# A change to a kernel

A Trainium2 kernel in raw Bass. Each change is traced through the code before it is run; then its result is given, and at the end why.

## The inputs

From the reference program:

~~~python
D_MODEL = 1024
BATCH = 1
SEQ = 1024
DEPTH = 2
GRID_W = 64
CTX_LEN = 256
N_EVEN = (DEPTH + 1) // 2
N_ODD = DEPTH // 2
MOD_CHUNKS = 6
EPS = 1e-6
CHUNK = 128
GMLP_GROUP_W = 128
D_GMLP = D_MODEL // 2
GMLP_GROUPS = D_GMLP // GMLP_GROUP_W
FOURIER_GROUP_W = 128
D_FOURIER = D_MODEL // 2
FOURIER_GROUPS = D_FOURIER // FOURIER_GROUP_W
EVEN_IN = 2 * D_GMLP + D_FOURIER
EVEN_MIX = D_GMLP + D_FOURIER
HEAD_DIM = 64
N_HEADS = (D_MODEL // 2) // HEAD_DIM
N_KV_HEADS = 2
Q_PER_KV = N_HEADS // N_KV_HEADS
WINDOW = 128
ATT_BLOCK = 128
AXIS_DIM = HEAD_DIM // 2
ROPE_BASE = 10000.0
D_CONV = D_MODEL // 2
CONV_WIDTH = 3
Q_W = N_HEADS * HEAD_DIM
KV_W = N_KV_HEADS * HEAD_DIM
ODD_SPLITS = (Q_W, Q_W + KV_W, Q_W + 2 * KV_W, Q_W + 2 * KV_W + D_CONV, Q_W + 2 * KV_W + 2 * D_CONV)
ODD_IN = Q_W + 2 * KV_W + 3 * D_CONV
ODD_MIX = Q_W + D_CONV
N_EXPERTS = 64
TOP_K = 6
D_EXPERT = 256
D_SHARED = 256
ROUTED_SCALE = 2.5
EXPERT_BLOCK = 128
_drawn_inputs = setup_inputs
def setup_inputs(seed: int = 0) -> dict:
    key = jax.random.key(seed)
    k = jax.random.split(key, 26)
    d = D_MODEL
    def nrm(kk, shape, scale):
        return jax.random.normal(kk, shape, jnp.float32) * scale
    return {
        "x": nrm(k[0], (BATCH, SEQ, d), 1.0),
        "c": nrm(k[1], (BATCH, d), 1.0),
        "ctx": nrm(k[2], (BATCH, CTX_LEN, d), 1.0),
        "c_ctx": nrm(k[3], (d,), 1.0),
        "ada_w": nrm(k[4], (DEPTH, d, MOD_CHUNKS * d), 0.01),
        "ada_b": nrm(k[5], (DEPTH, MOD_CHUNKS * d), 0.02),
        "norm1_g": 1.0 + nrm(k[6], (DEPTH, d), 0.02),
        "norm2_g": 1.0 + nrm(k[7], (DEPTH, d), 0.02),
        "ev_w_in": nrm(k[8], (N_EVEN, d, EVEN_IN), d ** -0.5),
        "ev_w_s": nrm(k[9], (N_EVEN, GMLP_GROUPS, CHUNK, CHUNK), CHUNK ** -0.5),
        "ev_b_s": 1.0 + nrm(k[10], (N_EVEN, GMLP_GROUPS, CHUNK), 0.02),
        "ev_w_out": nrm(k[11], (N_EVEN, EVEN_MIX, d), EVEN_MIX ** -0.5),
        "od_w_in": nrm(k[12], (N_ODD, d, ODD_IN), d ** -0.5),
        "od_q_norm_g": 1.0 + nrm(k[13], (N_ODD, HEAD_DIM), 0.02),
        "od_k_norm_g": 1.0 + nrm(k[14], (N_ODD, HEAD_DIM), 0.02),
        "od_sink": nrm(k[15], (N_ODD, N_HEADS), 0.5),
        "od_conv_w": nrm(k[16], (N_ODD, CONV_WIDTH, D_CONV), CONV_WIDTH ** -0.5),
        "od_w_out": nrm(k[17], (N_ODD, ODD_MIX, d), ODD_MIX ** -0.5),
        "router_w": nrm(k[18], (DEPTH, d, N_EXPERTS), d ** -0.5),
        "router_b": nrm(k[19], (DEPTH, N_EXPERTS), 0.01),
        "exp_w_gate": nrm(k[20], (DEPTH, N_EXPERTS, d, D_EXPERT), d ** -0.5),
        "exp_w_up": nrm(k[21], (DEPTH, N_EXPERTS, d, D_EXPERT), d ** -0.5),
        "exp_w_down": nrm(k[22], (DEPTH, N_EXPERTS, D_EXPERT, d), D_EXPERT ** -0.5),
        "sh_w_gate": nrm(k[23], (DEPTH, d, D_SHARED), d ** -0.5),
        "sh_w_up": nrm(k[24], (DEPTH, d, D_SHARED), d ** -0.5),
        "sh_w_down": nrm(k[25], (DEPTH, D_SHARED, d), D_SHARED ** -0.5),
    }
def setup_inputs(seed=0):
    import zlib
    import numpy as np
    out = dict(_drawn_inputs(seed))
    spreads = {}
    factors = {'ctx': 4.28,
     'c_ctx': 2.861,
     'norm1_g': 3.633,
     'ev_b_s': 5.468,
     'od_q_norm_g': 49.982,
     'od_k_norm_g': 48.606,
     'od_sink': 8.0,
     'norm2_g': 3.302}
    for name, (base, spread) in spreads.items():
        noise = np.random.default_rng([zlib.crc32(name.encode()), seed]).standard_normal(out[name].shape)
        drawn = base * np.exp(spread * noise) if base else spread * noise
        out[name] = __import__('jax').numpy.asarray(drawn.astype(out[name].dtype))
    for name, factor in factors.items():
        out[name] = (out[name] * factor).astype(out[name].dtype)
    return out
~~~

## The kernel

This version passes the check below. Parts that the changes do not touch are left out, as marked.

~~~python
from contextlib import ExitStack
import numpy as np
import concourse.bass as bass
from concourse import mybir
F32, BF16, I32, U32 = mybir.dt.float32, mybir.dt.bfloat16, mybir.dt.int32, mybir.dt.uint32
ALU = mybir.AluOpType
ACT = mybir.ActivationFunctionType
AX = mybir.AxisListType
ds = bass.ds
P = 128
D = 1024
KT = D // P
SEQ, CTX = 1024, 256
LT, CT = SEQ // P, CTX // P
NT = LT + CT
TOK = SEQ + CTX
# ... lines 17 to 19 left out
HEADS, KVH, DH = 8, 2, 64
QW, KVW = HEADS * DH, KVH * DH
ODD_IN = QW + 2 * KVW + 3 * HALF
ROPE = DH // 4
NE, TOPK, DE = 64, 6, 256
SCALE_ROUTED = 2.5
MOD = 6 * D
BANK = 512
# ... lines 28 to 36 left out
RING = 4
W_COLS = 20480
class Machine:
    def __init__(self, nc, ctx, io):
        self.nc, self.ctx, self.io, self.sems = nc, ctx, io, {}
        def sb(name, shape, dt=F32):
            return ctx.enter_context(nc.sbuf_tensor(name, shape, dt))
        self.ht = sb("ht", [P, KT * TOK])
        self.arena = sb("arena", [P, W_COLS + KT * TOK])
        self.w = self.arena[:, 0:W_COLS]
        self.mx = self.arena[:, W_COLS:W_COLS + KT * TOK]
        self.bc = sb("bc", [P, 4 * D])
        self.gt = sb("gt", [P, 2 * D])
        self.st = sb("st", [P, 2 * D])
        self.kv = sb("kv", [P, NT * 2 * KVW])
        self.ident = sb("ident", [P, P])
        self.ones = sb("ones", [P, P], BF16)
        self.before = sb("before", [P, P], BF16)
# ... lines 55 to 61 stand in the diff
        self.slots = sb("slots", [P, TABLE, 2], I32)
        self.index = self.kv[:, NT * NE:NT * NE + 4].bitcast(I32)
        self.regs = self.kv[0:1, 1024:1024 + 3 * P].bitcast(I32)
        self.ps = ctx.enter_context(nc.psum_tensor("ps", [P, 8 * BANK], F32))
        def dram(name, shape, dt=F32):
            return nc.dram_tensor(name, shape, dt).ap()
        self.modrow = dram("modrow", [2, 2, MOD])
        self.xres = dram("xres", [TOK, D])
        self.h2 = dram("h2", [TOK + P, D])
# ... lines 71 to 73 left out
        self.stage_done = self.sem("stage_done")
    def sem(self, name):
        if name not in self.sems:
            self.sems[name] = self.ctx.enter_context(self.nc.semaphore(name))
        return self.sems[name]
    def bank(self, n, cols=BANK):
        return self.ps[:, n * BANK:n * BANK + cols]
# ... lines 81 to 83 left out
def wait_some(eng, sem, value):
    if not (isinstance(value, int) and value == 0):
        eng.wait_ge(sem, value)
def settle(eng, sem):
    eng.sem_inc(sem)
def bcast(row, parts=P):
    return row.partition_broadcast(parts)
def along(ap, axis, shape):
    return ap.unsqueeze(axis).broadcast_to(shape)
class Stage:
    def __init__(self, m):
        self.m, self.nc = m, m.nc
        self.mine = []
    def signals(self, stage, names):
        return [self.own(f"{stage}_{name}") for name in names.split()]
    def own(self, name):
        self.mine.append(self.m.sem(name))
        return self.mine[-1]
    def sync(self, sp):
        pass
    def pool(self, pool):
        pass
# ... lines 106 to 111 left out
class Setup(Stage):
    def __init__(self, m):
        super().__init__(m)
        self.made, self.loaded, self.stored = self.signals("setup", "made loaded stored")
    def sync(self, sp):
        m, io = self.m, self.m.io
        sp.dma_start(m.st[:, 0:KT], io["c"].rearrange("o (p k) -> (o p) k", k=KT)).then_inc(self.loaded, 16)
        sp.dma_start(m.st[:, KT:2 * KT], io["c_ctx"].rearrange("(p k) -> p k", k=KT)).then_inc(self.loaded, 16)
        sp.wait_ge(self.made, 1)
        sp.dma_start(m.h2[DUMMY:DUMMY + P, :], m.bc[:, 0:D]).then_inc(self.stored, 16)
        sp.dma_start(m.y[DUMMY:DUMMY + P, :], m.bc[:, 0:D]).then_inc(self.stored, 16)
        sp.wait_ge(self.stored, 32)
# ... lines 124 to 135 stand in the diff
        g.memset(m.band[:, :], 0.0)
        g.iota(m.iota_e[:, :], [[1, NE]], base=0, channel_multiplier=0, allow_small_or_imprecise_dtypes=True)
        g.iota(m.iota_blk[:, :], [[0, 1]], base=0, channel_multiplier=P, allow_small_or_imprecise_dtypes=True)
        pool.drain()
        g.affine_select(out=m.ident[:, :], in_=m.ident[:, :], compare_op=ALU.not_equal, fill=1.0, base=0,
                        pattern=[[-1, P]], channel_multiplier=1)
        g.affine_select(out=m.before[:, :], in_=m.before[:, :], compare_op=ALU.is_gt, fill=0.0, base=0,
                        pattern=[[1, P]], channel_multiplier=-1)
        g.affine_select(out=m.band[:, 0:P], in_=m.band[:, 0:P], compare_op=ALU.is_ge, fill=MASKED, base=0,
                        pattern=[[1, P]], channel_multiplier=-1)
# ... lines 146 to 204 stand in the diff
        self.wl = self.own(f"in_w")
        if layer == 0:
            self.win, self.cols, self.tiles = EVEN_IN, [(HALF, HALF)], range(NT)
        else:
            self.win, self.cols, self.tiles = ODD_IN, [(0, QW), (QW, 2 * KVW)], range(NT)
    def weights(self):
        return self.m.w[:, 0:KT * self.win].rearrange("p (k n) -> p k n", k=KT)
    def parts(self, t):
        return self.cols if self.layer == 0 or t < LT else self.cols[1:]
# ... lines 214 to 223 left out
    def sync(self, sp):
        m, io, L = self.m, self.m.io, self.layer
        win = io["ev_w_in" if L == 0 else "od_w_in"][0].rearrange("(p k) n -> p k n", k=KT)
        for i, (row, seg) in enumerate(((0, 1), (0, 0), (1, 1), (1, 0))):
            sp.dma_start(m.bc[:, i * D:(i + 1) * D],
                         bcast(m.modrow[L, row, seg * D:(seg + 1) * D])).then_inc(self.mods, 16)
# ... lines 230 to 261 left out
    def act(self, act):
        m, a = self.m, self.nc.scalar
        for t in range(NT + 2):
# ... lines 265 to 278 left out
            if t >= 2:
                u = t - 2
                act.wait_ge(self.rows, u + 1)
                for i in range(2 - len(self.parts(u)), 2):
                    part = self.cols[i] if len(self.cols) == 2 else self.cols[0]
# ... lines 284 to 320 left out
        m, te = self.m, self.nc.tensor
# ... lines 322 to 345 left out
        last = te.transpose(m.ps[:, bank * BANK + k * P:bank * BANK + (k + 1) * P], by_slab[:, k, :], m.ident[:, :])
    return last
TOKEN_CHUNKS = [(0, 512), (512, 512), (1024, 256)]
class EvenProjections(Stage):
    def __init__(self, m):
        super().__init__(m)
        self.ws, self.wst, self.wst_sb, self.gelu_v, self.stats = self.signals("ev", "ws wst wst_sb gelu_v stats")
        self.std, self.vn, self.product, self.done, self.spatial = self.signals("ev", "std vn product done spatial")
        self.gated, self.bias = self.signals("ev", "gated bias")
    def sync(self, sp):
        m, io = self.m, self.m.io
# ... lines 357 to 368 left out
        m, te = self.m, self.nc.tensor
# ... lines 370 to 394 left out
        for q, (_, slab, c0, n) in enumerate(self.chunks()):
# ... lines 396 to 405 left out
    def dve(self, dve):
# ... lines 407 to 422 left out
        for i in range(G):
            part = self.v_rows()[:, i * P:(i + 1) * P]
# ... lines 425 to 428 left out
        bias = m.st[:, 0:512].rearrange("p (g n) -> p g n", g=4)
# ... lines 430 to 436 left out
class Fourier(Stage):
    H = SEQ // 2
    def __init__(self, m):
        super().__init__(m)
        self.tables, self.channel, self.spread_a, self.spread_d, self.cosine = self.signals("fft", "tables channel spread_a spread_d cosine")
        self.sine, self.sin_sb, self.folded, self.ctx_sum, self.ctx_out = self.signals("fft", "sine sin_sb folded ctx_sum ctx_out")
    def sync(self, sp):
        m, io = self.m, self.m.io
# ... lines 445 to 452 left out
        m, te = self.m, self.nc.tensor
# ... lines 454 to 491 left out
    def act(self, act):
        m, a = self.m, self.nc.scalar
        for t in range(NT):
            act.wait_ge(self.channel, t + 1)
            a.copy(self.spectrum(t)[:, 0:512], m.bank(2 * (t % 2))).then_inc(self.spread_a, 1)
        for g in range(4):
# ... lines 498 to 500 left out
            a.copy(m.st[:, (g % 2) * 512:(g % 2 + 1) * 512], m.bank(3 * (g % 2) + 1)).then_inc(self.sin_sb, 1)
        for g in range(4):
            act.wait_ge(self.ctx_sum, g + 1)
            a.copy(m.mx[:, (4 + g) * TOK + SEQ:(5 + g) * TOK], m.bank(6 + g % 2, CTX)).then_inc(self.ctx_out, 1)
    def dve(self, dve):
        m, v, H = self.m, self.nc.vector, self.H
        for t in range(NT):
            dve.wait_ge(self.channel, t + 1)
            v.tensor_copy(self.spectrum(t)[:, 512:1024], m.bank(2 * (t % 2) + 1)).then_inc(self.spread_d, 1)
        for g in range(4):
            out = m.mx[:, (4 + g) * TOK:(4 + g) * TOK + SEQ]
            cosines, sines = m.bank(3 * (g % 2)), m.st[:, (g % 2) * 512:(g % 2 + 1) * 512]
            dve.wait_ge(self.cosine, g + 1)
            dve.wait_ge(self.sin_sb, g + 1)
# ... lines 515 to 534 stand in the diff
        return self.m.w[:, self.W_Y + (t % 2) * D:self.W_Y + (t % 2 + 1) * D]
    def x(self, t):
        return self.m.st[:, (t % 2) * D:(t % 2 + 1) * D]
    def load_weights(self, sp):
        m, io, L = self.m, self.m.io, self.layer
        wout = io["ev_w_out" if L == 0 else "od_w_out"][0].rearrange("(k p) n -> p k n", p=P)
        sp.dma_start(m.w[:, 0:KT * D].rearrange("p (k n) -> p k n", k=KT), wout).then_inc(self.wl, 16)
        sp.dma_start(m.w[:, self.W_ROUTER:self.W_HROW].rearrange("p (k n) -> p k n", k=KT),
                     io["router_w"][L].rearrange("(p k) n -> p k n", k=KT)).then_inc(self.wl, 16)
    def sync(self, sp):
        m, io, L = self.m, self.m.io, self.layer
        self.load_weights(sp)
        for i, (row, seg) in enumerate(((0, 4), (0, 3), (1, 4), (1, 3))):
            sp.dma_start(m.bc[:, i * D:(i + 1) * D],
                         bcast(m.modrow[L, row, seg * D:(seg + 1) * D])).then_inc(self.mods, 16)
        for row in range(2):
            sp.dma_start(m.gt[:, row * D:(row + 1) * D],
                         bcast(m.modrow[L, row, 2 * D:3 * D])).then_inc(self.mods, 16)
        n = self.tiles
        for t in range(n + 1):
            if t < n:
                tok = slice(t * P, (t + 1) * P)
                if t >= 2:
                    sp.wait_ge(self.hready, t - 1)
                    sp.wait_ge(self.xs[t % 2], 16 * (t // 2))
# ... lines 560 to 563 left out
                sp.dma_start(self.x(t), src).then_inc(self.xl[t % 2], 16)
            if t >= 1:
                u = t - 1
                tok = slice(u * P, (u + 1) * P)
                sp.wait_ge(self.x_new, u + 1)
                sp.dma_start(m.xres[tok, :], self.x(u)).then_inc(self.xs[u % 2], 16)
                sp.wait_ge(self.hready, u + 1)
                sp.dma_start(m.h2[tok, :], self.hrow(u)).then_inc(self.hs[u % 2], 16)
        for i in range(2):
            sp.wait_ge(self.xs[i], 8 * n)
            sp.wait_ge(self.hs[i], 8 * n)
    def act(self, act):
        m, a = self.m, self.nc.scalar
        n = self.tiles
        for t in range(n + 2):
            if t < n:
                act.wait_ge(self.x_new, t + 1)
                act.drain()
                a.activation(m.w[:, self.W_JUNK:self.W_JUNK + D], self.x(t), ACT.Square,
                             accum_out=m.ss[:, t:t + 1]).then_inc(self.squared, 1)
                act.wait_ge(self.varied, t + 1)
                a.activation(m.rstd[:, t:t + 1], m.rstd[:, t:t + 1], ACT.Sqrt).then_inc(self.rooted, 1)
            if 1 <= t <= n:
                u = t - 1
                act.wait_ge(self.transposed, u + 1)
                a.copy(self.ht_part(u, 0), m.bank(4).rearrange("p (k n) -> p k n", k=4)).then_inc(self.hta, 1)
# ... lines 590 to 596 stand in the diff
    def dve(self, dve):
        m, v = self.m, self.nc.vector
# ... lines 599 to 604 stand in the diff
                b = 2 * (t % 2) * BANK
                v.tensor_tensor(self.ytmp(t), m.ps[:, b:b + D], m.gt[:, c * D:(c + 1) * D], ALU.mult).then_inc(self.gated_y, 1)
                dve.wait_ge(self.xl[t % 2], 16 * (t // 2 + 1))
                dve.drain()
                v.tensor_tensor(self.x(t), self.x(t), self.ytmp(t), ALU.add).then_inc(self.x_new, 1)
                dve.wait_ge(self.squared, t + 1)
                v.tensor_scalar(m.rstd[:, t:t + 1], m.ss[:, t:t + 1], 1.0 / D, EPS, ALU.mult, ALU.add).then_inc(self.varied, 1)
                dve.wait_ge(self.rooted, t + 1)
# ... lines 613 to 620 left out
                v.tensor_tensor(self.hrow(t), self.hrow(t), m.bc[:, (2 * c + 1) * D:(2 * c + 2) * D],
                                ALU.add).then_inc(self.hready, 1)
            if t >= 1:
                u = t - 1
                dve.wait_ge(self.transposed, u + 1)
                v.tensor_copy(self.ht_part(u, 1), m.bank(5).rearrange("p (k n) -> p k n", k=4)).then_inc(self.htd, 1)
    def pe(self, pe):
        m, te = self.m, self.nc.tensor
        n = self.tiles
        pe.wait_ge(self.wl, 32)
        wout = m.w[:, 0:KT * D].rearrange("p (k n) -> p k n", k=KT)
        router = m.w[:, self.W_ROUTER:self.W_HROW].rearrange("p (k n) -> p k n", k=KT)
        for t in range(n + 2):
            if t < n:
                if t >= 2:
                    pe.wait_ge(self.gated_y, t - 1)
                for h in range(2):
                    for k in range(KT):
# ... lines 639 to 644 stand in the diff
                pe.wait_ge(self.htd, u + 1)
# ... lines 646 to 652 stand in the diff
                u = t - 1
                pe.wait_ge(self.hready, u + 1)
                if u >= 1:
                    pe.wait_ge(self.hta, u)
                    pe.wait_ge(self.htd, u)
                transpose_rows(te, m, self.hrow(u), 4).then_inc(self.transposed, 1)
class OddProjections(Stage):
    ROPE_AT = KT * ODD_IN
    GAIN_AT = ROPE_AT + 2 * LT * 2 * ROPE
    STD_AT = GAIN_AT + 2 * DH
    NSTD = LT * HEADS + NT * KVH
    CONV_AT = STD_AT + NSTD
    QTMP_AT = 20480 - 2 * QW
# ... lines 666 to 672 stand in the diff
        sp.dma_start(m.w[:, self.ROPE_AT:self.ROPE_AT + 2 * n], io["rope"]).then_inc(self.tables, 16)
        sp.dma_start(m.w[:, self.GAIN_AT:self.GAIN_AT + DH], bcast(io["od_q_norm_g"][0])).then_inc(self.tables, 16)
        sp.dma_start(m.w[:, self.GAIN_AT + DH:self.GAIN_AT + 2 * DH], bcast(io["od_k_norm_g"][0])).then_inc(self.tables, 16)
# ... lines 676 to 688 left out
        m, te = self.m, self.nc.tensor
        w = m.w[:, 0:KT * ODD_IN].rearrange("p (k n) -> p k n", k=KT)
        users = (self.gin_out, self.z_out, self.out_done)
        for n, (_, _, col, half) in enumerate(self.products()):
# ... lines 693 to 712 left out
    def dve(self, dve):
# ... lines 714 to 738 left out
        gain = m.w[:, self.GAIN_AT:self.GAIN_AT + 2 * DH]
# ... lines 740 to 773 left out
        for half in range(2):
# ... lines 775 to 787 left out
        for half in range(2):
# ... lines 789 to 793 left out
class Attention(Stage):
# ... lines 795 to 803 left out
    def __init__(self, m):
        super().__init__(m)
        self.sink, self.padded, self.kt_made, self.keys_sb, self.q_row = self.signals("att", "sink padded kt_made keys_sb q_row")
        self.q_t, self.q_sb, self.scored, self.unloaded, self.maxed = self.signals("att", "q_t q_sb scored unloaded maxed")
        self.exped, self.turned, self.pt_sb, self.product, self.o_sb = self.signals("att", "exped turned pt_sb product o_sb")
        self.o_t, self.o_out, self.pe_settled = self.signals("att", "o_t o_out pe_settled")
# ... lines 810 to 826 left out
    def tiles(self, eng, body):
# ... lines 828 to 833 left out
        m, io = self.m, self.m.io
        sp.dma_start(self.negated_sink(), bcast(io["od_sink"][0])).then_inc(self.sink, 16)
    def pool(self, pool):
        m, g = self.m, self.nc.gpsimd
        for h in range(KVH):
            g.memset(m.ht[0:DH, h * self.KCOLS:h * self.KCOLS + P], 0.0)
            g.memset(m.ht[0:DH, h * self.KCOLS + (LT + 1) * P:h * self.KCOLS + (LT + 2) * P], 0.0)
        vr = self.v_rows().rearrange("p (t c) -> p t c", c=KVW)
        g.memset(vr[:, 0, :], 0.0)
        g.memset(vr[:, LT + 1, :], 0.0)
        kv = m.kv[:, :].rearrange("p (t c) -> p t c", t=NT)
        g.tensor_copy(vr[:, 1:LT + 1, :], kv[:, 0:LT, KVW:])
        g.tensor_copy(vr[:, LT + 2:, :], kv[:, LT:, KVW:])
        masks = m.w[:, self.MASK_AT:self.SMALL_AT].rearrange("p (i c) -> p i c", i=3)
        for i in range(3):
            g.tensor_copy(masks[:, i, :], m.band[:, :])
        pool.drain()
        g.memset(masks[:, 0, 0:P], MASKED)
        g.memset(masks[:, 2, 2 * P:], MASKED)
        pool.drain()
        g.memset(m.gt[:, 1024:1025], 0.0).then_inc(self.padded, 1)
        for t in range(2):
            g.tensor_copy(m.gt[:, t * QW:(t + 1) * QW], m.bc[:, t * QW:(t + 1) * QW]).then_inc(self.q_row, 1)
        with pool.Fori(0, (LT - 2) // 2) as u:
            for half in range(2):
                t = 2 * u + (2 + half)
                pool.wait_ge(self.q_t, 4 * u + 2 * (half + 1))
                g.tensor_copy(m.gt[:, half * QW:(half + 1) * QW], m.bc[:, ds(t * QW, QW)]).then_inc(self.q_row, 1)
    def transpose_q(self, pe, t, tp, half):
        m, te = self.m, self.nc.tensor
# ... lines 864 to 871 left out
        m, te = self.m, self.nc.tensor
# ... lines 873 to 880 left out
        m, te = self.m, self.nc.tensor
# ... lines 882 to 892 left out
        m, te = self.m, self.nc.tensor
# ... lines 894 to 898 left out
        m, te = self.m, self.nc.tensor
# ... lines 900 to 904 left out
        for half in range(2):
# ... lines 906 to 1031 left out
class Route(Stage):
# ... lines 1033 to 1036 left out
    SIG, SEL, OH, PR, MASKF, MASKB = 0, 640, 1280, 5120, 8960, 9600
    SCATTER_FROM = 4
    def __init__(self, m, layer, tiles, experts):
        super().__init__(m)
        self.shared_w, self.bias, self.gate_up, self.silu_done, self.h_made = self.signals("route", "shared_w bias gate_up silu_done h_made")
        self.h_t, self.ht_sb, self.down, self.y_sb, self.sig = self.signals("route", "h_t ht_sb down y_sb sig")
        self.mask, self.ranked, self.default_made, self.default_stored, self.placed = self.signals("route", "mask ranked default_made default_stored placed")
        self.table, self.expert_out, self.regs_in = self.signals("route", "table expert_out regs_in")
        self.ys = [self.own(f"route_y{i}") for i in range(2)]
        self.scattered = m.sem(f"route_scattered_{layer}")
        self.layer, self.n, self.experts = layer, tiles, experts
    def gt(self, at, n):
        return self.m.gt[:, at:at + n]
    def sync(self, sp):
        m, io, L, n = self.m, self.m.io, self.layer, self.n
        for part in expert_parts(m, 2 * SLOT, io["sh_w_gate"][L], io["sh_w_up"][L], io["sh_w_down"][L]):
# ... lines 1053 to 1075 left out
    def pool(self, pool):
        m, g, n = self.m, self.nc.gpsimd, self.n
        g.iota(m.slots[:, :, 0], [[1, TABLE]], base=0, channel_multiplier=TABLE)
        ent = self.gt(self.ENT, n * TOPK * 2).bitcast(I32).rearrange("p (i c) -> p i c", c=2)
        g.iota(ent[:, :, 0].rearrange("p (t k) -> p t k", k=TOPK), [[P, n], [0, TOPK]], base=0, channel_multiplier=1)
        g.memset(self.gt(self.ONES, NE), 1.0).then_inc(self.default_made, 1)
        start, done = self.SCATTER_FROM, 0
        for t in range(n):
            pool.wait_ge(self.silu_done, 2 * t + 2)
            if t:
                pool.wait_ge(self.h_t, t)
            g.tensor_tensor(m.st[:, D + 512:D + 768], m.st[:, D:D + 256], m.st[:, D + 256:D + 512],
                            ALU.mult).then_inc(self.h_made, 1)
            if t < start:
                continue
            if t == start:
                pool.wait_ge(self.placed, 1)
                pool.wait_ge(self.default_stored, 16)
            upto = n * TOPK * (t - start + 1) // (n - start)
            for i in range(done, upto):
                g.indirect_dma_start(out=m.slot_table, out_offset=bass.IndirectOffsetOnAxis(
                    ap=self.gt(self.DK + i, 1).bitcast(I32), axis=0), in_=ent[:, i, :], in_offset=None).then_inc(self.scattered, 16)
            done = upto
# ... lines 1099 to 1101 left out
        m, te, n = self.m, self.nc.tensor, self.n
# ... lines 1103 to 1123 left out
        m, te, n = self.m, self.nc.tensor, self.n
# ... lines 1125 to 1154 left out
    def dve(self, dve):
        m, v, n = self.m, self.nc.vector, self.n
        N = n * TOPK
        mx = lambda at, k: m.mx[:, at:at + k]
# ... lines 1159 to 1177 left out
        product = mx(self.PR, N * NE).rearrange("p (i e) -> p i e", e=NE)
# ... lines 1179 to 1236 left out
    both = w.rearrange("p (h k n) -> p k h n", h=2, k=KT)
    for k in range(KT):
        last = te.matmul(bank.rearrange("p (h n) -> p h n", h=2), tile(k), both[:, k], start=(k == 0), stop=(k == KT - 1))
# ... lines 1240 to 1242 left out
def down_product(te, m, h_t, w, bank):
    down = w.rearrange("p (k n) -> p k n", k=2)
    for half in range(2):
        for k in range(2):
            last = te.matmul(m.bank(bank + half), h_t[:, k * P:(k + 1) * P], down[:, k, half * BANK:(half + 1) * BANK],
# ... lines 1248 to 1255 stand in the diff
        self.layer, self.nblk = layer, blocks_bound(tiles * P)
        self.wl = [self.own(f"moe_w{i}") for i in range(RING)]
        self.xl = [m.sem(f"moe_rows{i}_{layer}") for i in range(2)]
        self.added = m.sem(f"moe_added_{layer}")
    def load(self, sp, e, slot):
        io, L = self.m.io, self.layer
        for dst, src in expert_parts(self.m, slot * SLOT, *(
                io[f"exp_w_{s}"][L, ds(e, 1)].rearrange("o r n -> (o r) n") for s in ("gate", "up", "down"))):
            sp.dma_start(dst, src).then_inc(self.wl[slot], 16)
    def used(self, eng):
        return eng.value_load(self.m.regs[0:1, 2 * P:2 * P + 1], min_val=1, max_val=self.nblk)
    def blocks(self, eng, body):
        used = self.used(eng)
        body(0, 0, True)
        with eng.Fori(0, self.nblk // 2) as i:
            for half in range(2):
                b = 2 * i + (1 + half)
                with eng.If(b < used):
                    body(b, 1 - half, False)
        return eng.value_load(self.m.regs[0:1, 2 * P + 1:2 * P + 2], min_val=0, max_val=self.nblk - 1)
    def sync(self, sp):
# ... lines 1277 to 1282 stand in the diff
                first = sp.value_load(m.regs[0:1, ds(P + e - (RING - 1), 1)], min_val=0, max_val=self.nblk)
                sp.wait_ge(self.down, first + 1)
                self.load(sp, e, slot)
        for slot in range(RING):
            sp.wait_ge(self.wl[slot], 48 * NE // RING + 1)
    def rows(self, parity):
        return self.m.bc[:, parity * D:(parity + 1) * D]
    def rows_t(self, parity):
        return self.m.bc[:, (2 + parity) * D:(3 + parity) * D]
    def pool(self, pool):
# ... lines 1293 to 1298 left out
        def fetch(b, parity, taken):
            take_index(b, parity, taken)
            g.indirect_dma_start(out=self.rows(parity), out_offset=None, in_=m.h2, in_offset=bass.IndirectOffsetOnAxis(
                ap=m.index[:, parity:parity + 1], axis=0)).then_inc(self.xl[parity], 16)
        def scatter(b, i):
# ... lines 1304 to 1307 left out
            g.indirect_dma_start(out=m.y, out_offset=bass.IndirectOffsetOnAxis(ap=m.index[:, i:i + 1], axis=0),
                                 in_=m.st[:, 0:D], in_offset=None, compute_op=ALU.add).then_inc(self.added, 16)
# ... lines 1310 to 1319 left out
        final = self.blocks(pool, body)
# ... lines 1321 to 1332 left out
    def pe(self, pe):
        m, te = self.m, self.nc.tensor
# ... lines 1335 to 1363 left out
        final = self.blocks(pe, body)
        turn_h(final)
        down(final, expert(final))
    def gate(self, b):
        return self.m.slots[:, ds(b, 1), 1:2].rearrange("p b c -> p (b c)").bitcast(F32)
    def act(self, act):
# ... lines 1370 to 1391 left out
        final = self.blocks(act, body)
        h_out(final)
        y_out(final)
    def dve(self, dve):
# ... lines 1396 to 1399 left out
        def y_out(b):
            dve.wait_ge(self.down, b + 2)
            wait_some(dve, self.added, 16 * b)
            v.tensor_scalar(m.st[:, 512:1024], m.bank(5), self.gate(b), None, ALU.mult).then_inc(self.y_d, 1)
        half_d(0, 0)
        def body(b, parity, first):
            dve.wait_ge(self.silu_done, b + 1)
            wait_some(dve, self.h_t, b)
            v.tensor_tensor(m.st[:, D + 256:D + 512], m.st[:, D:D + 256], m.bank(0)[:, 256:512], ALU.mult).then_inc(self.h_made, 1)
            half_d(b + 1, 1 - parity)
            if not first:
# ... lines 1411 to 1457 stand in the diff
            for n, stage in enumerate(stages):
                stage.sync(sp)
                m.meet(sp, 2 * n + 1)
# ... lines 1461 to 1511 left out
def kernel(**inputs):
# ... lines 1513 to 1517 left out
    io = {name: nc.dram_tensor(name, a.shape, mybir.dt.from_np(a.dtype), kind="ExternalInput").ap()
          for name, a in arrays.items()}
    io["out"] = nc.dram_tensor("out", (1, SEQ, D), F32, kind="ExternalOutput").ap()
    build(nc, io)
    return run_bass_kernel_spmd(nc, [arrays], core_ids=[0]).results[0]["out"]
~~~

## The check

Each version is built for the chip and then run in the instruction-level simulator with its race detector on. The run must end, and the outputs must be finite and agree with the reference within bounds. A version can fail by a data race, a semaphore race, a deadlock, NaN or inf, wrong values, a read of memory that it has not written, or a refusal by the build. The simulator fills memory that was never written with NaN and refuses most reads of bytes that still belong to an earlier tile.

## Change 1, to the kernel above

~~~diff
--- before.py
+++ after.py
@@ -55,7 +55,7 @@
         self.iota_e = sb("iota_e", [P, NE])
         self.iota_blk = sb("iota_blk", [P, 1])
         self.band = sb("band", [P, 3 * P])
-        self.cond = sb("cond", [P, KT, 2])
+        self.cond = sb("cond", [P, KT, 32])
         self.ss = sb("ss", [P, NT])
         self.rstd = sb("rstd", [P, NT])
         self.logits = self.kv[:, 0:NT * NE].rearrange("p (t e) -> p t e", e=NE)
@@ -124,12 +124,14 @@
     def act(self, act):
         m = self.m
         act.wait_ge(self.loaded, 32)
-        self.nc.scalar.activation(m.cond[:, :, :].rearrange("p k c -> p c k"),
+        act.wait_ge(self.made, 2)
+        self.nc.scalar.activation(m.cond[:, :, 0:2].rearrange("p k c -> p c k"),
                                   m.st[:, 0:2 * KT].rearrange("p (c k) -> p c k", c=2), ACT.Silu)
     def pool(self, pool):
         m, nc = self.m, self.nc
         g = nc.gpsimd
         g.memset(m.bc[:, 0:D], 0.0).then_inc(self.made, 1)
+        g.memset(m.cond[:, :, :], 0.0).then_inc(self.made, 1)
         g.memset(m.ident[:, :], 0.0)
         g.memset(m.ones[:, :], 1.0)
         g.memset(m.before[:, :], 1.0)
@@ -146,59 +148,66 @@
         g.affine_select(out=m.band[:, 2 * P:], in_=m.band[:, 2 * P:], compare_op=ALU.is_ge, fill=MASKED, base=0,
                         pattern=[[-1, P]], channel_multiplier=1)
 class Modulation(Stage):
-    CHUNKS = MOD // BANK
-    RING = 5
+    SLAB = MOD
+    RING = 3
+    GROUPS = 4
+    COLS = MOD // GROUPS
     def __init__(self, m, layer):
         super().__init__(m)
-        self.product, self.evacuated, self.ready, self.rows, self.stored = self.signals("mod", "product evacuated ready rows stored")
+        self.product, self.rows, self.ready, self.stored = self.signals("mod", "product rows ready stored")
         self.layer = layer
-        self.chunk = [self.own(f"mod_chunk{i}") for i in range(self.RING)]
-    def wchunk(self, j):
-        s = (j % self.RING) * KT * BANK
-        return self.m.w[:, s:s + KT * BANK].rearrange("p (k n) -> p k n", k=KT)
+        self.slab = [self.own(f"mod_slab{i}") for i in range(self.RING)]
+    def wslab(self, k):
+        s = (k % self.RING) * self.SLAB
+        return self.m.w[:, s:s + self.SLAB]
     def sync(self, sp):
         m, io, L = self.m, self.m.io, self.layer
         w = io["ada_w"][L].rearrange("(p k) n -> p k n", k=KT)
-        for j in range(self.CHUNKS):
-            if j >= self.RING:
-                sp.wait_ge(self.product, j - self.RING + 1)
-            sp.dma_start(self.wchunk(j), w[:, :, j * BANK:(j + 1) * BANK]).then_inc(self.chunk[j % self.RING], 16)
-            if j == 0:
-                sp.dma_start(m.mx[0:2, 0:MOD], bcast(io["ada_b"][L], 2)).then_inc(self.rows, 16)
-                sp.dma_start(m.mx[0:2, MOD:MOD + D], bcast(io["norm1_g"][L], 2)).then_inc(self.rows, 16)
-                sp.dma_start(m.mx[0:2, MOD + D:MOD + 2 * D], bcast(io["norm2_g"][L], 2)).then_inc(self.rows, 16)
+        for k in range(KT):
+            if k >= self.RING:
+                sp.wait_ge(self.product, k - self.RING + 1)
+            sp.dma_start(self.wslab(k), w[:, k, :]).then_inc(self.slab[k % self.RING], 16)
+            if k == 0:
+                for g in range(self.GROUPS):
+                    part = slice(32 * g, 32 * g + 32)
+                    sp.dma_start(m.mx[part, 0:self.COLS],
+                                 bcast(io["ada_b"][L, g * self.COLS:(g + 1) * self.COLS], 32)).then_inc(self.rows, 16)
+                    gain = io["norm1_g" if g < 2 else "norm2_g"][L, (g % 2) * BANK:(g % 2 + 1) * BANK]
+                    sp.dma_start(m.mx[part, self.COLS:self.COLS + BANK], bcast(gain, 32)).then_inc(self.rows, 16)
         sp.wait_ge(self.ready, 1)
-        sp.dma_start(m.modrow[L], m.ht[0:2, 0:MOD]).then_inc(self.stored, 16)
-        sp.wait_ge(self.stored, 16)
+        for g in range(self.GROUPS):
+            sp.dma_start(m.modrow[L, :, g * self.COLS:(g + 1) * self.COLS],
+                         m.ht[32 * g:32 * g + 2, 0:self.COLS]).then_inc(self.stored, 16)
+        sp.wait_ge(self.stored, 64)
     def pe(self, pe):
-        m = self.m
-        for j in range(self.CHUNKS):
-            pe.wait_ge(self.chunk[j % self.RING], 16 * (j // self.RING + 1))
-            if j >= 4:
-                pe.wait_ge(self.evacuated, j - 3)
-            for k in range(KT):
-                last = self.nc.tensor.matmul(m.bank(j % 4)[0:2, :], m.cond[:, k, :], self.wchunk(j)[:, k, :],
-                                             start=(k == 0), stop=(k == KT - 1))
+        m, te = self.m, self.nc.tensor
+        for k in range(KT):
+            pe.wait_ge(self.slab[k % self.RING], 16 * (k // self.RING + 1))
+            for q in range(self.COLS // BANK):
+                for g in range(self.GROUPS):
+                    c = g * self.COLS + q * BANK
+                    last = te.matmul(m.ps[32 * g:32 * g + 32, q * BANK:(q + 1) * BANK], m.cond[:, k, :],
+                                     self.wslab(k)[:, c:c + BANK], start=(k == 0), stop=(k == KT - 1))
             last.then_inc(self.product, 1)
     def dve(self, dve):
         m, v = self.m, self.nc.vector
-        row = m.ht[0:2, 0:MOD]
-        dve.wait_ge(self.rows, 48)
-        for j in range(self.CHUNKS):
-            c = slice(j * BANK, (j + 1) * BANK)
-            dve.wait_ge(self.product, j + 1)
-            v.tensor_tensor(row[:, c], m.bank(j % 4)[0:2, :], m.mx[0:2, c], ALU.add).then_inc(self.evacuated, 1)
-        dve.drain()
-        for i, g in ((1, 0), (4, 1)):
-            part = row[:, i * D:(i + 1) * D]
-            last = v.scalar_tensor_tensor(part, part, 1.0, m.mx[0:2, MOD + g * D:MOD + (g + 1) * D], ALU.add, ALU.mult)
+        row = m.ht[:, 0:self.COLS]
+        dve.wait_ge(self.rows, 16 * 2 * self.GROUPS)
+        dve.wait_ge(self.product, KT)
+        v.tensor_tensor(row, m.ps[:, 0:self.COLS], m.mx[:, 0:self.COLS], ALU.add)
+        dve.drain()
+        for g in range(self.GROUPS):
+            c = slice(2 * BANK, 3 * BANK) if g % 2 == 0 else slice(0, BANK)
+            part = row[32 * g:32 * g + 32, c]
+            last = v.scalar_tensor_tensor(part, part, 1.0, m.mx[32 * g:32 * g + 32, self.COLS:self.COLS + BANK],
+                                          ALU.add, ALU.mult)
         last.then_inc(self.ready, 1)
 class NormIn(Stage):
     def __init__(self, m, layer):
         super().__init__(m)
-        self.mods, self.xfree, self.squared, self.varied, self.rooted = self.signals("in", "mods xfree squared varied rooted")
-        self.hready, self.transposed, self.hta, self.htd, self.rows = self.signals("in", "hready transposed hta htd rows")
-        self.rows_out, self.x_new = self.signals("in", "rows_out x_new")
+        self.mods, self.x_new, self.squared, self.varied, self.rooted = self.signals("norm", "mods x_new squared varied rooted")
+        self.hready, self.transposed, self.hta, self.htd = self.signals("norm", "hready transposed hta htd")
+        self.rows, self.rows_out = self.signals("in", "rows rows_out")
         self.layer = layer
         self.xl = [self.own(f"in_x{i}") for i in range(2)]
         self.xs = [self.own(f"in_xs{i}") for i in range(2)]
@@ -515,20 +524,92 @@
             v.tensor_tensor(out[:, 0:H], cosines, sines, ALU.subtract)
             v.tensor_copy(out[:, H:H + 1], m.bank(3 * (g % 2) + 2, 1))
             v.tensor_tensor(out[:, SEQ - 1:H:-1], cosines[:, 1:H], sines[:, 1:H], ALU.add).then_inc(self.folded, 1)
+class SideModulation:
+    STEPS = 24
+    RING = 3
+    AT = 13824
+    GAIN_AT = AT + 3 * 4 * BANK
+    ROW_AT = NT * NE
+    def __init__(self, m, own, layer):
+        self.m, self.nc, self.layer = m, m.nc, layer
+        self.product, self.rows, self.passed, self.evacuated = (own(f"side_{x}") for x in ("product", "rows", "passed", "evacuated"))
+        self.ready, self.stored = own("side_ready"), own("side_stored")
+        self.chunk = [own(f"side_chunk{i}") for i in range(self.RING)]
+    def wchunk(self, i):
+        s = self.AT + (i % self.RING) * 4 * BANK
+        return self.m.w[:, s:s + 4 * BANK]
+    def row(self):
+        return self.m.kv[:, self.ROW_AT:self.ROW_AT + 3 * BANK]
+    def gain(self):
+        return self.m.w[:, self.GAIN_AT:self.GAIN_AT + BANK]
+    def pool(self, pool):
+        m, io, L, g = self.m, self.m.io, self.layer, self.nc.gpsimd
+        bias = io["ada_b"][L].rearrange("(q g n) -> g q n", q=3, g=4)
+        w = io["ada_w"][L].rearrange("(p k) n -> p k n", k=KT)
+        for i in range(self.STEPS):
+            q, k = divmod(i, KT)
+            if i >= self.RING:
+                pool.wait_ge(self.product, i - self.RING + 1)
+            g.dma_start(self.wchunk(i), w[:, k, q * 4 * BANK:(q + 1) * 4 * BANK]).then_inc(self.chunk[i % self.RING], 16)
+            if i == 0:
+                for s in range(4):
+                    part = slice(32 * s, 32 * s + 32)
+                    g.dma_start(self.row()[part, :].rearrange("p (q n) -> p q n", q=3), bcast(bias[s], 32)).then_inc(self.rows, 16)
+                    of = io["norm2_g" if s < 2 else "norm1_g"][L, (s % 2) * BANK:(s % 2 + 1) * BANK]
+                    g.dma_start(self.gain()[part, :], bcast(of, 32)).then_inc(self.rows, 16)
+        pool.wait_ge(self.ready, 1)
+        out = m.modrow[L].rearrange("r (q g n) -> g r q n", q=3, g=4)
+        for s in range(4):
+            g.dma_start(out[s], self.row()[32 * s:32 * s + 2, :].rearrange("p (q n) -> p q n", q=3)).then_inc(self.stored, 16)
+        pool.wait_ge(self.stored, 64)
+    def steps_in(self, t):
+        q, part = divmod(t, 3)
+        return range(KT * q + 3 * part, KT * q + min(3 * part + 3, KT)) if q < 3 else range(0)
+    def step(self, pe, i):
+        m, te = self.m, self.nc.tensor
+        q, k = divmod(i, KT)
+        pe.wait_ge(self.chunk[i % self.RING], 16 * (i // self.RING + 1))
+        if k == 0 and q:
+            pe.wait_ge(self.evacuated, q)
+        for s in range(4):
+            last = te.matmul(m.ps[32 * s:32 * s + 32, 7 * BANK:8 * BANK], m.cond[:, k, :],
+                             self.wchunk(i)[:, s * BANK:(s + 1) * BANK], start=(k == 0), stop=(k == KT - 1))
+        last.then_inc(self.product, 1)
+    def take(self, dve, q):
+        m, v = self.m, self.nc.vector
+        if q == 0:
+            dve.wait_ge(self.rows, 128)
+        dve.wait_ge(self.product, KT * (q + 1))
+        part = self.row()[:, q * BANK:(q + 1) * BANK]
+        v.tensor_tensor(part, m.bank(7), part, ALU.add).then_inc(self.evacuated, 1)
+        if q == 1:
+            return
+        half = slice(64, 128) if q == 0 else slice(0, 64)
+        dve.wait_ge(self.evacuated, q + 1)
+        last = v.scalar_tensor_tensor(part[half, :], part[half, :], 1.0, self.gain()[half, :], ALU.add, ALU.mult)
+        if q == 2:
+            last.then_inc(self.ready, 1)
 class MixOut(Stage):
     def __init__(self, m, layer, tiles):
         super().__init__(m)
-        self.mods, self.wl, self.product, self.gated_y, self.x_new = self.signals("out", "mods wl product gated_y x_new")
-        self.squared, self.varied, self.rooted, self.hready, self.transposed = self.signals("out", "squared varied rooted hready transposed")
-        self.hta, self.htd, self.logit, self.logit_out = self.signals("out", "hta htd logit logit_out")
+        self.mods, self.x_new, self.squared, self.varied, self.rooted = self.signals("norm", "mods x_new squared varied rooted")
+        self.hready, self.transposed, self.hta, self.htd = self.signals("norm", "hready transposed hta htd")
+        self.wl, self.product, self.gated_y, self.logit, self.logit_out = self.signals("out", "wl product gated_y logit logit_out")
         self.layer, self.tiles = layer, tiles
         self.xl = [self.own(f"out_x{i}") for i in range(2)]
         self.xs = [self.own(f"out_s{i}") for i in range(2)]
         self.hs = [self.own(f"out_h{i}") for i in range(2)]
+        self.side = SideModulation(m, self.own, 1) if layer == 0 else None
+    def logit_bank(self, t):
+        c = 6 * BANK + (t % 2) * NE
+        return self.m.ps[:, c:c + NE]
     W_ROUTER = KT * D
     W_HROW = W_ROUTER + KT * NE
     W_Y = W_HROW + 2 * D
     W_JUNK = W_Y + 2 * D
+    def pool(self, pool):
+        if self.side:
+            self.side.pool(pool)
     def hrow(self, t):
         return self.m.w[:, self.W_HROW + (t % 2) * D:self.W_HROW + (t % 2 + 1) * D]
     def ytmp(self, t):
@@ -590,7 +671,7 @@
             if t >= 2:
                 u = t - 2
                 act.wait_ge(self.logit, u + 1)
-                a.copy(m.logits[:, u, :], m.bank(6 + u % 2, NE)).then_inc(self.logit_out, 1)
+                a.copy(m.logits[:, u, :], self.logit_bank(u)).then_inc(self.logit_out, 1)
     def ht_part(self, t, half):
         m = self.m
         return m.ht[:, half * 4 * TOK:(half + 1) * 4 * TOK].rearrange("p (k n) -> p k n", k=4)[:, :, t * P:(t + 1) * P]
@@ -599,6 +680,10 @@
         n = self.tiles
         dve.wait_ge(self.mods, 96)
         for t in range(n + 1):
+            if self.side:
+                for q in range(3):
+                    if t == 3 * (q + 1):
+                        self.side.take(dve, q)
             if t < n:
                 c = 0 if t < LT else 1
                 dve.wait_ge(self.product, t + 1)
@@ -639,6 +724,9 @@
                         last = te.matmul(m.bank(2 * (t % 2) + h), m.mx[:, k * TOK + t * P:k * TOK + (t + 1) * P],
                                          wout[:, k, h * BANK:(h + 1) * BANK], start=(k == 0), stop=(k == KT - 1))
                 last.then_inc(self.product, 1)
+                if self.side:
+                    for i in self.side.steps_in(t):
+                        self.side.step(pe, i)
             if t >= 2:
                 u = t - 2
                 pe.wait_ge(self.hta, u + 1)
@@ -646,7 +734,7 @@
                 if u >= 2:
                     pe.wait_ge(self.logit_out, u - 1)
                 for k in range(KT):
-                    last = te.matmul(m.bank(6 + u % 2, NE), m.ht[:, k * TOK + u * P:k * TOK + (u + 1) * P],
+                    last = te.matmul(self.logit_bank(u), m.ht[:, k * TOK + u * P:k * TOK + (u + 1) * P],
                                      router[:, k, :], start=(k == 0), stop=(k == KT - 1))
                 last.then_inc(self.logit, 1)
             if 1 <= t <= n:
@@ -666,7 +754,7 @@
     def __init__(self, m):
         super().__init__(m)
         self.tables, self.means, self.std, self.product, self.gin_out = self.signals("odd", "tables means std product gin_out")
-        self.z_out, self.out_done, self.padded = self.signals("odd", "z_out out_done padded")
+        self.z_out, self.out_done = self.signals("odd", "z_out out_done")
     def sync(self, sp):
         m, io = self.m, self.m.io
         n = LT * 2 * ROPE
@@ -1248,8 +1336,9 @@
                              start=(k == 0), stop=(k == 1))
     return last
 class Experts(Stage):
-    def __init__(self, m, layer, tiles):
+    def __init__(self, m, layer, tiles, output=None):
         super().__init__(m)
+        self.output = output
         self.index, self.x_t, self.xt_a, self.xt_d, self.gate_up = self.signals("moe", "index x_t xt_a xt_d gate_up")
         self.silu_done, self.h_made, self.h_t, self.ht_sb, self.down = self.signals("moe", "silu_done h_made h_t ht_sb down")
         self.y_a, self.y_d, self.pool_settled = self.signals("moe", "y_a y_d pool_settled")
@@ -1277,6 +1366,8 @@
         m = self.m
         for e in range(2, RING):
             self.load(sp, e, e)
+        if self.output:
+            self.output.early(sp)
         with sp.Fori(1, NE // RING) as i:
             for slot in range(RING):
                 e = RING * i + slot
@@ -1411,47 +1502,63 @@
                 y_out(b - 1)
         y_out(self.blocks(dve, body))
 class Output(Stage):
+    ON_POOL = (2, 5, 7)
     def __init__(self, m):
         super().__init__(m)
-        self.gate, self.gated, self.ready = self.signals("final", "gate gated ready")
-        self.xl = [self.own(f"final_x{i}") for i in range(2)]
-        self.xs = [self.own(f"final_s{i}") for i in range(2)]
+        self.scaled_d, self.scaled_p, self.ready_d, self.ready_p = self.signals("final", "scaled_d scaled_p ready_d ready_p")
+        self.out_done = self.own("final_out")
+        self.yl = [self.own(f"final_y{t}") for t in range(LT)]
+        self.xl = m.sem("final_x")
     def x(self, t):
-        return self.m.bc[:, (t % 2) * D:(t % 2 + 1) * D]
+        return self.m.ht[:, t * D:(t + 1) * D]
     def y(self, t):
-        return self.m.bc[:, (2 + t % 2) * D:(3 + t % 2) * D]
+        return self.m.w[:, t * D:(t + 1) * D]
+    def gate(self):
+        return self.m.ht[:, LT * D:(LT + 1) * D]
+    def early(self, sp):
+        m = self.m
+        sp.dma_start(self.gate(), bcast(m.modrow[1, 0, 5 * D:6 * D])).then_inc(self.xl, 16)
+        for t in range(LT):
+            sp.dma_start(self.x(t), m.xres[t * P:(t + 1) * P, :]).then_inc(self.xl, 16)
     def sync(self, sp):
         m, out = self.m, self.m.io["out"]
-        sp.dma_start(m.gt[:, 0:D], bcast(m.modrow[1, 0, 5 * D:6 * D])).then_inc(self.gate, 16)
-        for t in range(LT + 1):
-            if t < LT:
-                if t >= 2:
-                    sp.wait_ge(self.xs[t % 2], 16 * (t // 2))
-                    sp.wait_ge(self.ready, t - 1)
-                sp.dma_start(self.x(t), m.xres[t * P:(t + 1) * P, :]).then_inc(self.xl[t % 2], 16)
-                sp.dma_start(self.y(t), m.y[t * P:(t + 1) * P, :]).then_inc(self.xl[t % 2], 16)
-            if t:
-                u = t - 1
-                sp.wait_ge(self.ready, u + 1)
-                sp.dma_start(out[0, u * P:(u + 1) * P, :], self.x(u)).then_inc(self.xs[u % 2], 16)
-        for i in range(2):
-            sp.wait_ge(self.xs[i], 16 * LT // 2)
+        for t in range(LT):
+            sp.dma_start(self.y(t), m.y[t * P:(t + 1) * P, :]).then_inc(self.yl[t], 16)
+        done_d = done_p = 0
+        for t in range(LT):
+            if t in self.ON_POOL:
+                done_p += 1
+                sp.wait_ge(self.ready_p, done_p)
+            else:
+                done_d += 1
+                sp.wait_ge(self.ready_d, done_d)
+            sp.dma_start(out[0, t * P:(t + 1) * P, :], self.x(t)).then_inc(self.out_done, 16)
+        sp.wait_ge(self.out_done, 16 * LT)
+    def pool(self, pool):
+        m, g = self.m, self.nc.gpsimd
+        pool.wait_ge(self.xl, 16 * (LT + 1))
+        for i, t in enumerate(self.ON_POOL):
+            pool.wait_ge(self.yl[t], 16)
+            g.tensor_tensor(self.y(t), self.y(t), self.gate(), ALU.mult).then_inc(self.scaled_p, 1)
+            pool.wait_ge(self.scaled_p, i + 1)
+            g.tensor_tensor(self.x(t), self.x(t), self.y(t), ALU.add).then_inc(self.ready_p, 1)
     def dve(self, dve):
         m, v = self.m, self.nc.vector
-        dve.wait_ge(self.gate, 16)
-        for t in range(LT):
-            dve.wait_ge(self.xl[t % 2], 32 * (t // 2 + 1))
-            v.tensor_tensor(self.y(t), self.y(t), m.gt[:, 0:D], ALU.mult)
-            dve.drain()
-            v.tensor_tensor(self.x(t), self.x(t), self.y(t), ALU.add).then_inc(self.ready, 1)
+        dve.wait_ge(self.xl, 16 * (LT + 1))
+        for i, t in enumerate(x for x in range(LT) if x not in self.ON_POOL):
+            dve.wait_ge(self.yl[t], 16)
+            v.tensor_tensor(self.y(t), self.y(t), self.gate(), ALU.mult).then_inc(self.scaled_d, 1)
+            dve.wait_ge(self.scaled_d, i + 1)
+            v.tensor_tensor(self.x(t), self.x(t), self.y(t), ALU.add).then_inc(self.ready_d, 1)
 def build(nc, io, upto=99):
     with ExitStack() as ctx:
         m = Machine(nc, ctx, io)
-        experts = [Experts(m, 0, NT), Experts(m, 1, LT)]
+        output = Output(m)
+        experts = [Experts(m, 0, NT), Experts(m, 1, LT, output)]
         stages = [Setup(m), Modulation(m, 0), NormIn(m, 0), EvenProjections(m), Fourier(m), MixOut(m, 0, NT),
                   Route(m, 0, NT, experts[0]), experts[0],
-                  Modulation(m, 1), NormIn(m, 1), OddProjections(m), Attention(m), MixOut(m, 1, LT),
-                  Route(m, 1, LT, experts[1]), experts[1], Output(m)][:upto]
+                  NormIn(m, 1), OddProjections(m), Attention(m), MixOut(m, 1, LT),
+                  Route(m, 1, LT, experts[1]), experts[1], output][:upto]
         block = ctx.enter_context(nc.Block())
         @block.sync
         def _(sp):
~~~

### Trace

1. Hunks in order.
   - Machine: `cond` grows to `[P, KT, 32]`.
   - Setup: Pool zeroes `cond` (`made` 2); ACT waits for it and writes columns 0:2.
   - Modulation: three slabs of 6144 columns in `w`, four column groups, PSUM banks 0-2, `ht` rows, and `stored` 64.
   - NormIn and MixOut: semaphores renamed to shared `norm_*`.
   - SideModulation: new, inside MixOut layer 0. It uses `w` from 13824, `kv` from 640 and bank 7.
   - MixOut: logits move from banks 6 and 7 to two 64-column pieces of bank 6.
   - OddProjections: `padded` dropped.
   - Experts: calls `output.early`, which loads `ht`.
   - Output: split between DVE and Pool.
   - Stage list: Modulation(1) removed.

2. SBUF space per partition. `ht` 40960, arena 122880, `bc` 16384, `gt` and `st` 16384, `kv` 10240: 206848. `ident`, `ones`, `before`, `iota_e`, `iota_blk`, `band`: 2820. `cond` 1024, `ss` and `rstd` 80. That makes 210772 before `slots`. Usable space is about 212,800, so about 2,000 bytes remain for `slots` at 8·TABLE. The value of TABLE is left out. The block bound for 1280 tokens is about 124, or 992 bytes. This fits, with roughly 1 KiB spare.

3. Setup. Does `sp.wait_ge(self.made, 1)` still mean the `bc` memset? Both increments come from Pool in issue order, and `bc` is first. ACT waits `made` 2 before overwriting columns 0:2, so the zeros cannot land later. Columns 2:32 are written before PE reads them.

4. Modulation ring. k=0,1,2 fill slabs 0,1,2. k=3 waits `product` 1 and PE waits slab[0] at 32. k=7 waits `product` 5, whose step 4 read slab 1, and its own count becomes 48. Slabs end at 18432, below 20480. Output partitions `32g:32g+32` are legal column tiles. Each start=True clears one bank and one quadrant, and no other open group shares that pair. `rows` receives 8 DMAs, 128, as waited.

5. Modulation indices. g=0 holds columns 0..1535, so segment 1 begins at local 1024, as `slice(2 * BANK, 3 * BANK)` says. g=1 starts at 1536 and its local 0:512 finishes segment 1. g=2 and g=3 do the same for 4096..5119 with `norm2_g`. The drain separates the add from the in-place scale. Four stores of `[2,1536]` give 64.

6. Side regions. `W_JUNK` is 12800 and ends at 13824, exactly `AT`. Three chunks end at 19968 and the gain ends at 20480. The `kv` row is 640..2175 of 2560, clear of logits 0..639. `index` and `regs` share those columns but are written in later stages. For q=0, s=2,3 cover 1024..2047 with `norm1_g` on half 64:128. For q=2, s=0,1 cover 4096..5119 with `norm2_g`. Both match.

7. Does the side work deadlock? PE at t=0,1,2 runs steps 0-2, 3-5, 6-7, and at t=3 runs 8-10. Step 8 waits `evacuated` 1. DVE gives it at the start of its t=3 by `take(0)`, which needs side product 8 from PE t=2. DVE's previous trip needs `transposed` 2, also from PE t=2. The middle case, step 16 at t=6, needs `take(1)` at DVE t=6, fed by steps through 15 at t=5. The last `take(2)` is at t=9 with product 24 from t=8. No cycle. Pool waits only on side products and `ready`.

8. Logit bank. Tile u now uses `c = 6 * BANK + (t % 2) * NE`, so consecutive tiles share bank 6 on all partitions. What keeps PE's matmul for tile u off the bank while ACT's `a.copy(m.logits[:, u, :], self.logit_bank(u))` reads tile u-1? PE waits `logit_out` only for u>=2, at u-1, which covers copies 0 through u-2. The copy of u-1 is not covered. At u=1 there is no such wait at all.

9. Could another wait supply the order? PE also waits `hta` u+1. ACT produces that in its iteration u+1, and in that same iteration the logits copy of u-1 comes after it. `htd` comes from DVE iteration u+1, which needs `rooted` from the beginning of ACT iteration u+1, again before the copy. The wait `gated_y` t-1 is earlier still. The side wait on `evacuated` leads to the start of DVE iteration t, which also needs no later ACT event than `rooted`. Nothing orders the pair.

10. Is it also near in time? Take the last trip, t=11, u=9. PE has no main product and waits `hta` 10 and `htd` 10, with `logit_out` 8. ACT finishes `hta` 10 in its iteration 10 and goes directly to the copy of tile 8, whose `logit` 9 is already there. PE writes bank 6 columns 64:128 as ACT reads columns 0:64. The Trainium skill's PSUM page says a TensorE write and a ScalarE read of one bank and quadrant collide even at disjoint columns. Before the change these were banks 6 and 7, and the same waits were enough. MixOut layer 1 repeats it.

11. Shared `norm_*` names. NormIn and MixOut are separated by other stages, and both list them through `own`. The clearing code is left out, and the shown stage order puts no two users side by side.

12. Output. `early` writes `ht` 0..9215 of 10240 during Experts and reads `xres` and `modrow[1]`, finished stages earlier. Shown Experts lines use `bc`, `st`, `kv`, `slots`; any use of `ht` would be in unseen lines. `final_x` reaches 144 and both consumers wait for 144. Pool takes tiles 2, 5, 7 with distinct `y` and `x`, and its second operation waits `scaled_p`. Each `yl[t]` has one DMA.

13. The forecast rests on bank 6. Slab, index, deadlock and output checks close, while the ACT read of tile u-1 and the PE write of tile u have no order and meet in one bank. The values would be right in a byte-level view, so the expected report is a PSUM bank conflict in MixOut layer 0. The remaining doubt is whether the detector works by bank.

Verdict before the run: it fails with a data race (chance of passing: 17 in 100).

### Result

The version failed with a data race.

~~~text
PsumBankConflict: PSUM bank conflict (core 0): PE WRITE(ps) and the earlier Activation READ(ps) both use PSUM bank 6, partitions 0-31, and nothing orders them: the earlier instruction is Activation instruction #94 and engine PE is only synchronized with Activation instructions through #93.
Prior Instruction I-2183 : ACT TensorCopy wait:S[out_logit]>=1 out=[dt.float32@kv_set:[[2560, 128], [1, 64]]] in=[dt.float32@ps_set+3072:[[4096, 128], [1, 64]]]  update:S[out_logit_out]++1
Current Instruction I-5771 :  PE Matmult wait:S[norm_htd]>=2 out=[dt.float32@ps_set+3136:[[4096, 128], [1, 64]]] in=[dt.float32@arena_set+8192:[[30720, 128], [1, 64]], dt.float32@ht_set+128:[[10240, 128], [1, 128]]] start_tensor_calc=True stop_tensor_calc=False tile_size=(128, 128) tile_position=(0, 0) 
~~~

## Trying a fix

Steps 8 to 10 found it: offsets 3072 and 3136 are tiles 0 and 1 in bank 6. PE, synchronized only through Activation #93, lacks ACT's copy #94. A repair needs `logit_out` u before tile u; bank 7 belongs to the side work.

~~~diff
--- before.py
+++ after.py
@@ -732,6 +732,6 @@
                 pe.wait_ge(self.hta, u + 1)
                 pe.wait_ge(self.htd, u + 1)
-                if u >= 2:
-                    pe.wait_ge(self.logit_out, u - 1)
+                if u >= 1:
+                    pe.wait_ge(self.logit_out, u)
                 for k in range(KT):
                     last = te.matmul(self.logit_bank(u), m.ht[:, k * TOK + u * P:k * TOK + (u + 1) * P],
~~~

Count u covers copies 0 through u-1, so ACT has left bank 6 before tile u is written, in both layers. The new risk is a cycle: the copy of u-1 sits in ACT iteration u+1 and needs `logit` u, `transposed` u+1 and DVE events fed by PE iteration u+1, all issued before PE iteration u+2. No cycle follows. A later fault in left-out lines, such as a use of `ht` during Experts, could still be hidden. Chance of passing: 84 in 100.

The patched version passed the check.

The run confirms that the wait ends the bank 6 conflict and that no deadlock or later fault shows in the simulator; the patched version was not run on a chip. It cures the fault with one count. It puts tile u's logits matmul, and the PE work queued behind it, after the copy of tile u-1. Layer 1 has no side work, so there another mend could return to banks 6 and 7; that is untested.

## Why change 1 failed

The rule is on the Trainium skill's PSUM page: two engines on one bank and quadrant must be ordered, even at disjoint columns. Before the change the same waits sufficed, because neighbouring tiles used banks 6 and 7 and `logit_out` u-1 covered the earlier user of the same bank. By that page a chip would be harmed if the accesses overlapped: `PSUM_COLLISION` and mostly wrong data for the reader.

The trace in hindsight. The forecast was right. Steps 8 and 9 decided it, and step 8 named u=1, "there is no such wait at all", which is the reported pair. Step 9 is inexact in one detail: it says that `htd` comes from DVE iteration u+1, "which needs `rooted` from the beginning of ACT iteration u+1". For layer 0's last tile, u=9, DVE iteration 10 fails `if t < n` and has no `rooted` wait; the finding is unaffected. Step 7 is also inexact where it says that Pool waits only on side products and `ready`: Pool also waits for `stored` at 64, which its own four stores raise, so the no-deadlock conclusion stands. Step 2 guessed TABLE and step 11 rested on left-out clearing code. The result settles step 13's doubt: the checker works by bank. The patched version, which keeps the rest of the change, also settles the space and shared-name doubts for this check.

To carry over. When double-buffered PSUM tiles are moved from two banks into columns of one bank, recount each wait for the previous tile's reader, since a wait that trails by two tiles no longer separates TensorE's write from ScalarE's read.
